# A change to a kernel

A Trainium2 kernel in raw Bass. Each change is traced through the code before it is run; then its result is given, and at the end why.

## The inputs

From the reference program:

~~~python
D_MODEL = 1024
BATCH = 1
SEQ = 1024
DEPTH = 1
CHUNK = 64
HEAD_DIM = 64
N_BRANCH = 4
BRANCH_WIDTH = D_MODEL // N_BRANCH
CONV_WIDTH = 3
SC_WIDTH = BRANCH_WIDTH
SB_HEADS = BRANCH_WIDTH // HEAD_DIM
SB_WIDTH = SB_HEADS * HEAD_DIM
SB_BLOCK = 128
RW_HEADS = BRANCH_WIDTH // HEAD_DIM
RW_WIDTH = RW_HEADS * HEAD_DIM
RW_DECAY_LORA = 64
RW_A_LORA = 64
RW_GATE_LORA = 128
RW_GN_EPS = 64e-5
RW_DECAY_SCALE = math.exp(-0.5)
SG_GROUPS = 4
SG_WIDTH = BRANCH_WIDTH
SG_GROUP_WIDTH = SG_WIDTH // SG_GROUPS
SG_CHUNK = 128
D_FF = ((8 * D_MODEL // 3 + 127) // 128) * 128
RMS_EPS = 1e-6
LN_EPS = 1e-5
SC_OFF = 0
SB_OFF = SC_OFF + 3 * SC_WIDTH
RW_OFF = SB_OFF + 3 * SB_WIDTH
RW_COLS = 3 * RW_WIDTH + RW_DECAY_LORA + RW_A_LORA + RW_GATE_LORA
SG_OFF = RW_OFF + RW_COLS
GATE_OFF = SG_OFF + 2 * SG_WIDTH
IN_COLS = GATE_OFF + N_BRANCH * D_MODEL
D_MIX = D_MODEL
A_HEAD_DIM = 64
A_HEADS = (D_MIX // 2) // A_HEAD_DIM
A_WIDTH = A_HEADS * A_HEAD_DIM
BLOCK = 128
B_HEADS = 8
def setup_inputs(seed=0):
    out = dict(first_inputs(seed))
    for name, value in second_inputs(seed + 1).items():
        if name != "x":
            out[name + "_2"] = value
    return out
def setup_inputs(seed=0):
    import zlib
    import numpy as np
    out = dict(_drawn_inputs(seed))
    spreads = {}
    factors = {'gate_b': 3.707,
     'rw_w2': 4.082,
     'rw_a0': 7.69,
     'rw_k_k': 8.0,
     'rw_k_a': 6.841,
     'rw_gn_g': 7.526,
     'rw_gn_b': 8.0,
     'sg_ln_g': 8.0,
     'sg_ln_b': 8.0,
     'sg_b': 6.434,
     'ffn_norm_g': 2.807,
     'rel_bias_2': 8.0,
     'norm_gain_2': 6.438,
     'a_q_gain_2': 8.0,
     'a_k_gain_2': 8.0,
     'q_c_gain_2': 8.0,
     'kv_c_gain_2': 8.0,
     'qn_gain_2': 8.0,
     'qr_gain_2': 8.0,
     'kn_gain_2': 8.0,
     'kr_gain_2': 8.0}
    for name, (base, spread) in spreads.items():
        noise = np.random.default_rng([zlib.crc32(name.encode()), seed]).standard_normal(out[name].shape)
        drawn = base * np.exp(spread * noise) if base else spread * noise
        out[name] = jnp.asarray(drawn.astype(out[name].dtype))
    for name, factor in factors.items():
        out[name] = (out[name] * factor).astype(out[name].dtype)
    return out
~~~

## The kernel

This version passes the check below. Parts that the changes do not touch are left out, as marked.

~~~python
import itertools
import math
from contextlib import ExitStack
import numpy as np
import concourse.bass as bass
from concourse import mybir
P = 128
T = 1024
D = 1024
KT = D // P
HALF = 512
NB = T // P
BW = 256
BT = BW // P
C = 64
# ... lines 16 to 19 left out
DQK = 96
# ... lines 21 to 25 left out
UNITS = 32
# ... lines 27 to 54 left out
T_UKV = T_IN2 + 24
T_UQ = T_UKV + 1
T_OUT = T_UQ + 2
# ... lines 58 to 76 left out
NORMED = tuple((n, kind, j) for n, (kind, j) in enumerate(LATENT) if kind in "krq")
# ... lines 78 to 98 left out
def block_dmas(t):
    if T_BR <= t < T_WO or t == T_IN2 + IN2_ORDER.index(19) or t == T_UQ:
        return 4
    return 2 if t in (T_UKV, T_UQ + 1) else 1
def loaded_value(t):
    return 16 * sum(block_dmas(s) for s in range(t % 2, t + 1, 2))
def block_columns(t):
    return 768 if T_UQ <= t < T_OUT else 1024
# ... lines 107 to 117 left out
SEMS = (
    "w_split", "prm_clear", "prm_in", "rel_in", "par_in", "h_ready", "x_out", "gate_ready",
    "y_split", "p_ready", "bias_rows", "bias_out", "at_s", "q_split", "kv_split", "pos_in",
# ... lines 121 to 124 left out
    "rk_z", "rk_th", "rk_lora", "rk_sig", "rk_kk1", "rk_square", "rk_ss", "rk_max", "rk_rinv", "rk_cum",
    "rk_exp", "rk_bonus", "rk_bonus_p", "rk_vb", "rk_prep", "rk_xg", "rk_mats", "rk_mats_taken",
    "rk_m_p", "rk_x", "rk_x_added", "rk_tok_t", "rk_tok0", "rk_tok1", "rk_diag", "rk_post", "rk_post0",
    "rk_post1", "rk_chain", "rk_local", "rk_state", "rk_y", "rk_y_sb", "rk_yc", "rk_yc_sb", "rk_yc_sq", "rk_var",
# ... lines 129 to 135 stand in the diff
    "gate_stored0", "gate_stored1", "gate_in0", "gate_in1", "gate_in2", "gate_in3", "x_back0",
    "x_back1", "table_in0", "table_in1", "table_in2", "stored0", "stored1", "pool_own", "act_own", "dve_own",
)
SECOND_USE = {
# ... lines 140 to 146 left out
    "out_halves": ("rk_yc", 2), "mid_in3": ("bias_out", 16), "rope_in0": ("rk_rstd", 2), "rope_in1": ("rk_var", 2),
}
def hybrid_layers(nc, x, mix_norm_g, w_in, gate_b, sc_conv_w, sc_out, sb_out, rw_mu, rw_w0, rw_w2,
# ... lines 150 to 158 left out
    with ExitStack() as ctx:
        base = [-(-nc.sbuf_base // 32) * 32]
        def at(name, shape, dtype, offset):
            return nc.alloc_sbuf_tensor_at(name, shape, dtype, offset=offset)
# ... lines 163 to 178 left out
        q_scaled = fixed("q_scaled", [P, 2])
# ... lines 180 to 194 left out
        W0 = X0 + 32768
        w_raw = at("w_raw", [P, 2, 1024], F32, W0)
        w_hi = at("w_hi", [P, 2, 1024], FR, W0 + 8192)
        w_lo = at("w_lo", [P, 2, 1024], FR, W0 + 16384)
        H0 = W0 + 24576
        h_hi = at("h_hi", [P, KT, T], FR, H0)
        h_lo = at("h_lo", [P, KT, T], FR, H0 + 32768)
        A0 = H0 + 65536
        K = 1024
# ... lines 204 to 251 left out
        rk_t = [at(f"rk_t{ft}", [P] + blocks, F32, o) for ft, o in enumerate((H0 + 44 * K, X0 + 16 * K))]
        rb_t = [at(f"rb_t{ft}", [P] + blocks, F32, o) for ft, o in enumerate((H0 + 48 * K, A0 + 32 * K))]
        nv = [at(f"nv{ft}", [P] + blocks, F32, A0 + o * K) for ft, o in enumerate((36, 52))]
        xa = [at(f"xa{ft}", [P] + blocks, F32, A0 + o * K) for ft, o in enumerate((48, 64))]
        xnv = [at(f"xnv{ft}", [P] + blocks, F32, X0 + o * K) for ft, o in enumerate((8, 12))]
        s_step = [at(f"s_step{ft}", [P, 2, NB, C], F32, A0 + o * K) for ft, o in enumerate((56, 60))]
        s_all = at("s_all", [P, NCH, 2, C], F32, H0 + 24 * K)
# ... lines 259 to 261 left out
        y_rstd = [at(f"y_rstd{ft}", [P, T], F32, H0 + (28, 44)[ft] * K) for ft in range(2)]
        y_hi = [at(f"y_hi{j}", [P, T], FR, H0 + o * K) for j, o in enumerate((0, 36, 16, 20, 4, 8, 28, 44))]
        y_lo = [at(f"y_lo{j}", [P, T], FR, o * K + (A0 if j < 4 else H0))
                for j, o in enumerate((0, 4, 8, 12, 12, 24, 48, 56))]
        gate_in = [at(f"gate_in{n}", [P, T], F32, o) for n, o in enumerate((
            A0 + 24 * K, H0 + 40 * K, A0 + 64 * K, A0 + 28 * K))]
        gate_first = at("gate_first", [P, T], F32, A0 + 36 * K)
        merged = at("merged", [P, 2, T], F32, A0 + 16 * K)
        gated = [at(f"gated{z}", [P, T], F32, H0 + o * K) for z, o in enumerate((52, 32))]
        m_hi = at("m_hi", [P, KT, T], FR, X0)
        m_lo = at("m_lo", [P, KT, T], FR, A0 + 32 * K)
        x_back = at("x_back", [P, 2, T], F32, H0 + 56 * K)
        x_mid = at("x_mid", [P, KT, T], F32, A0)
        first_place = {"B11": H0, "T1": H0 + 16 * K}
        rest = [X0 + 4 * K * n for n in range(8)] + [A0 + 32 * K + 4 * K * n for n in range(7)]
        def quad_place(quad, j):
# ... lines 278 to 280 left out
            return rest[3 * n + j - 1] if j else H0 + 32 * K + 4 * K * n
# ... lines 282 to 284 left out
        w_sum = [at(f"w_sum{z}", [P, HALF], F32, H0 + (52 + 2 * z) * K) for z in range(2)]
        up_raw = [w_raw, at("up_raw1", [P, 2, 1024], F32, H0 + 56 * K)]
        w_more = [tuple(at(f"w_{name}{r}", [P, HALF], FR, A0 + (16 * r + 2 * n) * K) for n, name in enumerate(("hi", "lo")))
# ... lines 288 to 293 left out
        g_tile = [[tuple(at(f"g_{name}{z}_{k}", [P, T], FR, o + (8 * k + 4 * n) * K) for n, name in enumerate(("hi", "lo")))
                   for k in range(4)] for z, o in enumerate((H0, X0))]
        q_2 = at("q_2", [P, 4, T], F32, X0)
        k_2 = at("k_2", [P, 4, T], F32, X0 + 16 * K)
# ... lines 298 to 303 left out
        k_rope = at("k_rope", [P, T], F32, A0 + 60 * K)
# ... lines 305 to 317 left out
        table = at("table", [P, 2, 2, T], F32, H0 + 48 * K)
        buckets = at("buckets", [33, 1152], F32, A0 + 56 * K)
        bias_vec = at("bias_vec", [HEADS_A, 1152], F32, A0 + 48 * K)
        att_s = at("att_s", [P, 4, 2, T], F32, H0)
        att_pt = at("att_pt", [P, 2, 2 * NB, P], F32, H0 + 32 * K)
        cq_hi = at("cq_hi", [P, 2, T], FR, H0 + 20 * K)
        cq_lo = at("cq_lo", [P, 2, T], FR, H0 + 28 * K)
        ckv_hi = at("ckv_hi", [P, 1, T], FR, A0 + 64 * K)
        ckv_lo = at("ckv_lo", [P, 1, T], FR, A0 + 56 * K)
        hsq = at("hsq", [P, 2, T], F32, H0)
# ... lines 328 to 337 stand in the diff
        mix_lo = at("mix_lo", [P, KT, T], FR, A0 + 16 * K)
        x_back2 = at("x_back2", [P, 2, T], F32, H0)
        x_out = at("x_out", [P, 2, T], F32, H0 + 8 * K)
        out_tok = at("out_tok", [P, 2, NB, P], F32, H0 + 16 * K)
        gp = ctx.enter_context(nc.psum_tensor("gp", [P, 2, T], F32))
        sm = ctx.enter_context(nc.psum_tensor("sm", [P, 4, HALF], F32))
        s = {name: ctx.enter_context(nc.semaphore(name)) for name in SEMS}
        past = {name: first for name, (_, first) in SECOND_USE.items()}
        for name, (one, _) in SECOND_USE.items():
# ... lines 347 to 350 left out
        def pcol(name, n=0):
            c = ROWS[name] + n
            return col[:, c:c + 1]
# ... lines 354 to 356 left out
        def weight_dmas(t):
# ... lines 358 to 363 left out
            if t < T_WO:
                return [(w_raw[:, z, 256 * n:256 * n + 256].rearrange("p (k c) -> p k c", k=2),
                         tile(w[0], P * (t - T_BR)))
                        for n, w in enumerate((sc_out, sg_out, sb_out, rw_out))]
# ... lines 368 to 386 left out
            if t < T_OUT:
                def heads(k, h, n, a, b):
                    return w_uq_2[0][P * k:P * k + P].rearrange("p (h c) -> p h c", c=DQK)[:, h:h + n, a:b]
                def place(k, a, b, c):
                    return w_raw[:, z, 384 * k + a:384 * k + b].rearrange("p (h c) -> p h c", c=c)
                if t == T_UQ:
                    return ([(place(k, 0, 256, 32), heads(k, 0, 8, C, DQK)) for k in range(2)]
                            + [(place(k, 256, 384, C), heads(k, 0, 2, 0, C)) for k in range(2)])
                return [(place(k, 0, 384, C), heads(k, 2, 6, 0, C)) for k in range(2)]
            return [(raw_block(z, 8), tile(w_out_2[0], P * (t - T_OUT)))]
        class Waits:
# ... lines 398 to 402 left out
            def after(self, ins):
                ins.then_inc(s[self.own], 1)
# ... lines 405 to 429 left out
        def w_slot(n):
# ... lines 431 to 433 left out
            c = slice(HALF * (r % 2), HALF * (r % 2) + HALF)
            return w_hi[:, r // 2, c], w_lo[:, r // 2, c]
        def w_quad(n):
            p, i = divmod(n, 7)
            raw = up_raw[p % 2]
            return (raw[:, 0, 0:HALF], w_sum[0][:, :], w_sum[1][:, :], raw[:, 1, 0:HALF], raw[:, 0, HALF:1024],
                    raw[:, 1, HALF:1024], w_sum[1][:, :])[i]
# ... lines 441 to 462 left out
        def at_unit(u):
            return u // 8 % 4, BLOCK_ORDER[u % 8]
        def at_place(u):
            return u % 4 if u < UNITS else (0, 3, 2, 1)[u % 4]
        def at_chunks(u):
            before = sum(BLOCK_ORDER[n] // 2 + 1 for n in range(u % 8))
            first = PAIR_CHUNKS * (u // 8) + before
            return [(c, first + c) for c in range(at_unit(u)[1] // 2 + 1)]
        def at_blocks(u, c):
            return [2 * k + hh for k in range(2 * c, min(2 * c + 2, at_unit(u)[1] + 1)) for hh in range(2)]
        def in_tile(n):
# ... lines 474 to 480 stand in the diff
            return gp[:, 1, HALF + P:HALF + 2 * P]
        def at_small(kind, u, hh=None):
            c = 96 + 8 * kind + 2 * (u % 4)
            return small[:, c:c + 2] if hh is None else small[:, c + hh:c + hh + 1]
        @block.sync
        def _(sp):
            wait = Waits(sp, None)
            def load_weights(t):
                if t >= 2:
                    sp.wait_ge(s["w_split"], t - 1)
# ... lines 491 to 497 left out
            rows = [("gate_b", gate_b[0]), ("sc_w", sc_conv_w[0]),
# ... lines 499 to 502 left out
            for name, a in rows:
# ... lines 504 to 511 left out
            for name, a in (("a_q", a_q_gain_2[0]), ("a_k", a_k_gain_2[0]), ("qn", qn_gain_2[0]), ("kn", kn_gain_2[0]),
                            ("qr", qr_gain_2[0]), ("kr", kr_gain_2[0])):
                r, n = ROWS[name], P // a.shape[0]
                sp.dma_start(prm[r:r + 1, 0, :].rearrange("o (n p) -> o n p", n=n),
                             a.rearrange("(o n p) -> o n p", o=1, n=1).to_broadcast([1, n, P // n])) \
# ... lines 517 to 523 left out
            for n, a in enumerate((sg_ln_g[0], sg_ln_b[0])):
# ... lines 525 to 579 left out
            for d in range(KT):
# ... lines 581 to 585 left out
                else:
                    sp.wait_ge(s["w_split"], T_FFN - 1 + d - (KT - 2))
# ... lines 588 to 645 left out
            sp.wait_ge(s["w_split"], T_UKV)
# ... lines 647 to 650 left out
            sp.wait_ge(s["at_s"], 2 * NB)
            load_weights(T_UKV)
            load_weights(T_UQ)
            sp.wait_ge(s["at_s"], 4 * NB)
# ... lines 655 to 667 stand in the diff
                wait("out_taken")
                sp.dma_start(out[0][P * a:P * (a + n), P * d:P * d + P].rearrange("(n p) c -> p n c", p=P),
                             out_tok[:, d % 2, a:a + n]).then_inc(s[f"stored{d % 2}"], 16)
            for d in range(KT):
                if d == 0:
                    sp.wait_ge(s["at_o"], 2 * UNITS)
# ... lines 674 to 686 left out
        def _(pool):
# ... lines 688 to 704 left out
            def split_weights(t):
# ... lines 706 to 716 left out
                pool.tensor_tensor(w_lo[:, t % 2, 0:n], w_raw[:, t % 2, 0:n], w_hi[:, t % 2, 0:n].bitcast(F32),
                                   ALU.subtract).then_inc(s["w_split"], 1)
# ... lines 719 to 749 left out
            def sb_cut(m):
                pool.wait_ge(s["sb_e"], sb_scores_through(m, m // 8))
                qb = m // 2
                for buf, fill in ((sb_sig[:, m % 2], 0.0), (sb_keep, 1.0)):
                    diag = buf[:, :, P * qb:P * qb + P]
                    ins = pool.affine_select(out=diag, in_=diag, pattern=[[0, 2], [-1, P]], compare_op=ALU.is_gt,
                                             fill=fill, base=0, channel_multiplier=1)
                ins.then_inc(s["sb_cut"], 1)
# ... lines 758 to 793 left out
            for ft in range(2):
                ends = small[:, 32 + 16 * ft:48 + 16 * ft].rearrange("p (u q) -> p q u", q=2)
                for q in range(2):
                    ins = pool.tensor_tensor(s_step[ft][:, q], masks[:, 0, :].unsqueeze(1).to_broadcast([P, NB, C]),
                                             ends[:, q].unsqueeze(2).to_broadcast([P, NB, C]), ALU.mult)
                ins.then_inc(s["rk_diag"], 1)
# ... lines 800 to 840 left out
            def pair_sums(p):
                raw = up_raw[p % 2]
                pool.wait_ge(s[f"up_in{p % 2}"], past[f"up_in{p % 2}"] + 32 * (p // 2 + 1))
                pool.tensor_tensor(w_sum[0][:, :], raw[:, 1, 0:HALF], raw[:, 1, HALF:1024], ALU.add) \
                    .then_inc(s["up_sum"], 1)
                pool.wait_ge(s["up_sum"], past["up_sum"] + 4 * p + 1)
                pool.tensor_tensor(w_sum[1][:, :], w_sum[0][:, :], raw[:, 0, 0:HALF], ALU.subtract) \
                    .then_inc(s["up_sum"], 1)
                pool.tensor_tensor(raw[:, 1, 0:HALF], raw[:, 0, 0:HALF], raw[:, 1, 0:HALF], ALU.subtract) \
# ... lines 850 to 879 left out
                split_weights(T_IN2 + 2 + n)
                for k in ((1,), (2,), (3, 4), (5, 6))[n]:
                    accumulate(2, k)
            for t in range(T_IN2 + 6, T_UQ + 1):
# ... lines 884 to 907 stand in the diff
            def split_mix(n):
                k = MIX_ORDER[n]
                z = (z_a, z_b)[k // 4][:, k % 4, :]
                pool.tensor_copy(mix_hi[:, n, :], z).then_inc(s["mix_high"], 1)
                pool.wait_ge(s["mix_high"], n + 1)
# ... lines 913 to 916 left out
            for j in range(4):
                pool.wait_ge(s["at_o_taken"], UNITS + NB * (j + 1))
# ... lines 919 to 923 left out
        def _(pe):
            wait = Waits(pe, None)
            def product(p, weights, rows, hi, lo, k0=0, split=None, low=None, halves=(0, 1), both=False):
                n = len(weights)
                for half in halves:
                    c = slice(HALF * half, HALF * half + HALF)
                    o = slot(p)[0:rows, c]
                    for k, (wh, wl) in enumerate(weights):
# ... lines 932 to 939 left out
            def whole(t, p, hi, lo, split=None, both=False):
                pe.wait_ge(s["w_split"], t + 1)
# ... lines 942 to 945 left out
            def follow(t, p, hi, lo, signal, late=0):
                pe.wait_ge(s["w_split"], t + 1)
                pe.wait_ge(s[f"p_free{p % 2}"], slot_frees(p) - late)
                for k in range(KT):
                    wait(signal)
                    wh, wl = ring(t, P * k, P * k + P)
                    for half in range(2):
                        c = slice(HALF * half, HALF * half + HALF)
# ... lines 954 to 958 left out
            def x_sums(e):
                pe.wait_ge(s["x_acc"], 6 * e + 6)
                pe.wait_ge(s["square"], KT * (e + 1))
                for half in range(2):
                    c = slice(HALF * half, HALF * half + HALF)
# ... lines 964 to 1050 left out
            def sb_scores(m, c):
                qb, ft = divmod(m, 2)
# ... lines 1053 to 1070 left out
            def sb_output(m, c, r):
                qb, ft = divmod(m, 2)
# ... lines 1073 to 1084 left out
            for g in range(32):
                pe.wait_ge(s["w_split"], T_GATE + g + 1)
                if g >= 2:
                    pe.wait_ge(s["gate_ready"], g - 1)
                for half in range(2):
# ... lines 1090 to 1093 left out
                    outputs, turns, scores = sb_pieces(2 * g + half)
# ... lines 1095 to 1214 left out
            def rk_rounds(ft, beside):
                pe.wait_ge(s["rk_mats_taken"], 5 * ft + 3)
                for n in range(1, 6):
# ... lines 1218 to 1228 left out
                    for hh in range(2):
# ... lines 1230 to 1232 left out
                        for u in range(NB):
# ... lines 1234 to 1238 left out
                            for q in range(2):
                                mm = pe.matmul(bank(4 + hh)[part(q), c], m_p[part(q), hh, u, :],
                                               inv_t[ft][part(q), hh, u, :], start=True, stop=True,
                                               skip_group_check=True)
                        mm.then_inc(s["rk_x"], 1)
                    beside(2 * (n - 1) + 1)
            def merge(d, n, halves=(0, 1)):
                t, q = T_BR + d, MERGE_ORDER.index((d, n))
                p = P_BR + q
                if halves[0] == 0:
                    pe.wait_ge(s["w_split"], t + 1)
# ... lines 1250 to 1312 left out
            for ch in range(1, NCH):
# ... lines 1314 to 1323 left out
                for ft in range(2):
                    for hh in range(2):
                        mm = pe.matmul(gp[part(hh), ft, HALF * q + C * u:HALF * q + C * u + C], s_all[part(hh), ch, ft, :],
                                       zr[part(hh), ft, C * ch:C * ch + C], start=False, stop=True,
                                       skip_group_check=True)
# ... lines 1329 to 1352 left out
            def up_product(p, i):
# ... lines 1354 to 1372 left out
                for j in range(4):
# ... lines 1374 to 1377 left out
                    mm = pe.matmul(o, wl, xh[:, :], start=False, stop=(j == 3), skip_group_check=True)
# ... lines 1379 to 1384 left out
            for c in range(6):
                for d in range(KT):
# ... lines 1387 to 1389 left out
                    pe.wait_ge(s["w_split"], t + 1)
# ... lines 1391 to 1393 left out
                    for k in range(n):
# ... lines 1395 to 1399 left out
                        for half in range(2):
                            cols = slice(HALF * half, HALF * half + HALF)
# ... lines 1402 to 1406 left out
            def turn_rope(view, place):
                for half in range(2):
                    c = slice(HALF * half, HALF * half + HALF)
                    mm = pe.matmul(sm[:, place + half, :], rope_turn[:, :], view[:, c], start=True, stop=True)
                mm.then_inc(s["rot"], 1)
            wait("quads")
            for n in range(24):
# ... lines 1414 to 1423 left out
                if 0 <= i < 12:
# ... lines 1425 to 1428 left out
                    for half in range(2):
                        mm = pe.matmul(sm[:, half, :], which[:, :], nsq[:, HALF * half:HALF * half + HALF],
                                       start=(i != 1), stop=(i != 0), skip_group_check=True)
# ... lines 1432 to 1443 left out
                elif i == 16:
                    pe.wait_ge(s["n2_rt"], 11)
                    pe.wait_ge(s["n2_q"], 3)
                    turn_rope(k_rope, 0)
            pe.wait_ge(s["v_taken"], 12)
            pe.wait_ge(s["rot_used"], 1)
            for z in range(2):
                pe.wait_ge(s[f"p_free{z}"], frees_before(P_LATENT))
            pe.wait_ge(s["n2_q"], 11)
            def attention(units, scores, s_buf, pt_buf, v):
# ... lines 1454 to 1467 stand in the diff
                        if r >= 3:
                            pe.wait_ge(s[f"at_pt_copied{(r - 3) % 2}"], (r - 3) // 2 + 1)
                        for n, b in enumerate(at_blocks(u, c)):
                            k, hh = divmod(b, 2)
# ... lines 1472 to 1474 left out
                def output(u):
                    if u >= 1:
                        pe.wait_ge(s["at_o_taken"], u)
                    j, qb = at_unit(u)
                    pe.wait_ge(s["at_root"], u + 1)
                    for hh in range(2):
                        pe.matmul(at_share_place()[C * hh:C * hh + C, :], at_small(2, u, hh).to_broadcast([P, C]),
                                  ident[:, :], start=True, stop=True, skip_group_check=True)
                    for c, r in at_chunks(u):
                        pe.wait_ge(s[f"at_pt_copied{r % 2}"], r // 2 + 1)
                        for b in at_blocks(u, c):
                            k, hh = divmod(b, 2)
                            mm = pe.matmul(at_o_place()[C * hh:C * hh + C, :],
                                           v[:, k, C * (2 * j + hh):C * (2 * j + hh) + C], pt_buf[:, u % 2, b, :],
                                           start=(k == 0), stop=(k == qb), skip_group_check=True)
# ... lines 1490 to 1492 left out
                for u in units:
                    turn(u)
                    if u + 3 in units:
                        z(u + 3)
# ... lines 1497 to 1506 stand in the diff
            def latent(n):
                kind, j = LATENT[n]
                p = P_LATENT + n
                if kind == "r":
                    pe.wait_ge(s["w_split"], T_UQ + 1)
                    pe.wait_ge(s["q_split"], 2)
                elif kind == "q" and j:
                    pe.wait_ge(s["w_split"], T_UQ + 2)
                pe.wait_ge(s[f"p_free{p % 2}"], frees_before(p))
                if kind == "t":
                    pe.wait_ge(s["n2_q"], 11 + 5 + j)
                    for half in range(2):
                        c = slice(HALF * half, HALF * half + HALF)
                        mm = pe.matmul(gp[:, p % 2, c], rope_turn[:, :], q_rope[j][:, c], start=True, stop=True)
                elif kind == "k":
                    mm = product(p, [ring(T_UKV, P * j, P * j + P)], P, ckv_hi, ckv_lo)
                elif kind == "v":
                    wh, wl = ring(T_UKV, HALF, 2 * HALF)
                    for half in range(2):
                        o, c = gp[:, p % 2, HALF * half:HALF * half + HALF], slice(P * (2 * j + half), P * (2 * j + half) + P)
# ... lines 1527 to 1529 left out
                else:
                    t, c = (T_UQ, P * j) if kind == "r" else (T_UQ, 256) if j == 0 else (T_UQ + 1, P * (j - 1))
                    mm = product(p, [ring(t, 384 * k + c, 384 * k + c + P) for k in range(2)], P, cq_hi, cq_lo)
                mm.then_inc(s["p_ready"], 1)
            def head_sums(i):
                kind = NORMED[i][1]
                pe.wait_ge(s["hn_sq"], i + 1)
                if i >= 2:
                    pe.wait_ge(s["hn_rt"], i - 1)
# ... lines 1539 to 1541 left out
                mm.then_inc(s["hn_ss"], 1)
            done = 0
            for n in range(len(LATENT) + 1):
                if n < len(LATENT):
                    latent(n)
                if done < len(NORMED) and NORMED[done][0] < n - (NORMED[done][1] == "k"):
                    head_sums(done)
                    done += 1
# ... lines 1550 to 1563 stand in the diff
                pe.wait_ge(s[f"p_free{p % 2}"], frees_before(p) + 1)
                if d >= 2:
                    wait("out_taken")
                for n in range(NB):
                    mm = pe.transpose(sm[:, 2 * (d % 2) + n // 4, P * (n % 4):P * (n % 4) + P],
# ... lines 1569 to 1579 left out
            for d in range(KT):
                t, p = T_OUT + d, P_OUT + d
                pe.wait_ge(s["w_split"], t + 1)
# ... lines 1583 to 1595 left out
        def _(act):
# ... lines 1597 to 1599 left out
            def x_high(k, gain):
                act.activation(h_hi[:, k, :], x_mid[:, k, :], ACT.Copy, scale=gain).then_inc(s["high"], 1)
# ... lines 1602 to 1613 left out
            for q in range(NB // 2):
                act.wait_ge(x_landed(2 * q), 32 if q else 48)
                for n in range(2 * q, 2 * q + 2):
                    ins = act.activation(squares[:, n % 2, :], x_tok[:, n, :], ACT.Square, accum_out=tok_ss[:, n:n + 1])
                wait.after(ins)
# ... lines 1619 to 1622 left out
            for i in range(16):
                half, k = divmod(i, KT)
                wait("h_ready")
                act.activation(h_hi[:, k, HALF * half:HALF * half + HALF], sm[:, i % 4, :], ACT.Copy,
                               scale=pcol("mix_g", k)).then_inc(s["high"], 1)
# ... lines 1628 to 1671 left out
            for step in range(64):
                if step % 2:
                    gate(step // 2)
                outputs, turns, scores = sb_pieces(step)
# ... lines 1676 to 1691 left out
            def sigmoids(ft):
                act.wait_ge(s["rk_lora"], ft + 1)
                act.activation(rk_f[ft][:, :], sm[:, 0:2, :].rearrange("p a b -> p (a b)"), ACT.Sigmoid,
                               bias=pcol("w0", ft)).then_inc(s["rk_sig"], 1)
                act.activation(rk_a[ft][:, :], sm[:, 2:4, :].rearrange("p a b -> p (a b)"), ACT.Sigmoid,
                               bias=pcol("a0", ft)).then_inc(s["rk_sig"], 1)
# ... lines 1698 to 1786 left out
            def quad_high(quad, j, src, gain=1.0):
                act.activation(x_quad[quad, j][0][:, :], src, ACT.Copy, scale=gain).then_inc(s["xs_high"], 1)
# ... lines 1789 to 1919 left out
            for n in range(24):
# ... lines 1921 to 1932 left out
                if 0 <= i < 12:
                    act.wait_ge(s["n2_ss"], i + 1)
                    if i >= 2:
                        act.wait_ge(s["n2_q"], i - 1)
# ... lines 1937 to 1967 left out
            act.wait_ge(s["rot_used"], 1)
            act.copy(ckv_hi[:, 0, :], c_kv[:, :]).then_inc(s["c_high"], 1)
            attention(range(UNITS), att_s, att_pt)
            act.wait_ge(s["at_o"], UNITS)
            for k in range(2):
                act.copy(cq_hi[:, k, :], c_q[:, k, :]).then_inc(s["c_high"], 1)
            def head_root(i):
                act.wait_ge(s["hn_ss"], i + 1)
                if i >= 2:
                    act.wait_ge(s["n2_q"], 11 + i - 1)
                root_of(hrt[:, i % 2, :], pair(i % 2), 32 if NORMED[i][1] == "r" else C, "hn_rt")
            at = {n: i for i, (n, _, _) in enumerate(NORMED)}
            for n in range(len(LATENT) + 1):
# ... lines 1981 to 1989 left out
                if n in at:
                    i = at[n]
                    act.wait_ge(s[f"p_free{p % 2}"], frees_before(p) + 1)
                    if i >= 2:
                        act.wait_ge(s["hn_ss"], i - 1)
                    act.activation(hsq[:, i % 2, :], raw_tile(*LATENT[n]), ACT.Square).then_inc(s["hn_sq"], 1)
# ... lines 1996 to 2011 left out
        def _(dve):
# ... lines 2013 to 2046 left out
            wait.after(dve.tensor_scalar(a_q_scaled[:, :], pcol("a_q"), -0.125, None, ALU.mult))
# ... lines 2048 to 2053 left out
            for n, name in enumerate(("qn", "qr")):
                wait.after(dve.tensor_scalar(q_scaled[:, n:n + 1], pcol(name), -DQK ** -0.5, None, ALU.mult))
# ... lines 2056 to 2063 left out
            for tt in range(NB):
                ins = dve.bn_stats(stats[:, tt, :], v_sg[:, tt, :])
            wait.after(ins)
            for tt in range(NB):
                ins = dve.bn_aggr(mean_var[:, tt, :], stats[:, tt, :])
            wait.after(ins)
# ... lines 2070 to 2072 left out
            for tt in range(NB):
                ins = dve.tensor_scalar(v_sg[:, tt, :], v_sg[:, tt, :], mean_var[:, tt, 0:1],
                                        small[:, 24 + tt:25 + tt], ALU.subtract, ALU.mult)
            wait.after(ins)
# ... lines 2077 to 2086 left out
            def gate_mixed(b):
# ... lines 2088 to 2091 left out
                wait.after(dve.tensor_tensor(mixed, mixed, sg_bias_t[:, ft, :].unsqueeze(1).to_broadcast([P, 4, P]),
# ... lines 2093 to 2096 left out
            for n in range(2):
# ... lines 2098 to 2104 left out
                wait.after(dve.tensor_scalar(acc, cx, pcol("sc_w", 4 + n), None, ALU.mult))
# ... lines 2106 to 2109 left out
                ins = dve.tensor_tensor(y_a[:, n, :], y_a[:, n, :], acc, ALU.mult)
                gate_mixed(2 + n)
            ins.then_inc(s["sc_done"], 1)
            for m in range(PAIRS):
                w = P * (m // 2 + 1)
                wait("sb_cut")
                for hh in range(2):
                    ins = dve.tensor_tensor_scan(sb_run[:, hh, 0:w][:, ::-1], sb_keep[:, hh, 0:w][:, ::-1],
                                                 ones_row[:, 0:w], 1.0, ALU.mult, ALU.mult)
                ins.then_inc(s["sb_run"], 1)
# ... lines 2120 to 2139 left out
            def prep_decay(ft):
# ... lines 2141 to 2144 left out
                wait.after(dve.tensor_scalar(rk_b[ft][:, :], rk_a[ft][:, :], pcol("k_a", ft), k_a_rest[:, ft:ft + 1],
# ... lines 2146 to 2148 left out
            def prep_keys(ft):
# ... lines 2150 to 2156 left out
                dve.scalar_tensor_tensor(e, zq, pcol("r_k", ft), zk, ALU.mult, ALU.mult).then_inc(s["rk_bonus"], 1)
# ... lines 2158 to 2296 left out
            def normed(ft):
                dve.wait_ge(s["rk_rstd"], ft + 1)
                wait.after(dve.tensor_tensor(yc[ft], yc[ft], y_rstd[ft][:, :], ALU.mult))
                wait.after(dve.scalar_tensor_tensor(yc[ft], yc[ft], pcol("gn_g", ft), rk_vb[ft], ALU.mult, ALU.add))
# ... lines 2301 to 2316 left out
            def quad_low(quad, j, src, gain=None):
                dve.wait_ge(s["xs_high"], past["xs_high"] + next(made))
                hi, lo = x_quad[quad, j]
                if gain is None:
                    ins = dve.tensor_tensor(lo[:, :], src, hi[:, :].bitcast(F32), ALU.subtract)
                else:
                    ins = dve.scalar_tensor_tensor(lo[:, :], src, gain, hi[:, :].bitcast(F32), ALU.mult, ALU.subtract)
                ins.then_inc(s["x_split"], 1)
# ... lines 2325 to 2459 left out
            def n2_normed(i):
                dve.wait_ge(s["n2_rt"], i)
                tiles = ([(c_q[:, k, :], pcol("q_c", k)) for k in range(2)] if i == 1
                         else [(c_kv[:, :], pcol("kv_c"))] if i == 2 else [(k_rope[:, :], pcol("kr"))] if i == 3
                         else [(q_2[:, i - 4, :], a_q_scaled[:, :])] if i < 8 else [(k_2[:, i - 8, :], pcol("a_k"))])
                for t, gain in tiles:
                    ins = dve.scalar_tensor_tensor(t, t, gain, nrt[:, :], ALU.mult, ALU.mult)
                ins.then_inc(s["n2_q"], 1)
            def add_rope(view, place, tmp):
                wait("rot")
                dve.tensor_tensor(tmp, sm[:, place:place + 2, :].rearrange("p a b -> p (a b)"), sin_t[:, :], ALU.mult)
                dve.tensor_tensor(view, view, cos_t[:, :], ALU.mult).then_inc(s["rope_mid"], 1)
                wait("rope_mid")
                dve.tensor_tensor(view, view, tmp, ALU.add).then_inc(s["rot_used"], 1)
            dve.wait_ge(s["root"], 2)
            for n in range(24):
# ... lines 2476 to 2496 left out
                elif 6 <= n < 10:
                    dve.wait_ge(s["root"], 3)
                    for k in range(2 * n - 12, 2 * n - 10):
                        dve.scalar_tensor_tensor(x_mid[:, k, :], x_mid[:, k, :], pcol("fin_g", k), fin_scale[:, :],
# ... lines 2501 to 2516 left out
                elif n == 17:
                    dve.wait_ge(s["sines"], 2)
                    dve.wait_ge(s["n2_q"], 3)
                    add_rope(k_rope[:, :], 0, k_tmp[:, :])
            def attention(units, table_of, s_buf, pt_buf, gate, step, beside=lambda u: None):
                def scores(u, hh):
                    w = P * (at_unit(u)[1] + 1)
                    dve.wait_ge(s["at_z"], 2 * u + hh + 1)
                    tab = table_of(u, hh)
                    dve.tensor_tensor_reduce(
                        out=s_buf[:, at_place(u), hh, 0:w],
                        in0=sm[:, 2 * hh:2 * hh + 2, :].rearrange("p a b -> p (a b)")[:, 0:w],
                        in1=tab[:, T - w:T], scale=1.0, scalar=3e38, op0=ALU.add, op1=ALU.min,
                        accum_out=at_small(0, u, hh)).then_inc(s["at_s"], 1)
                def roots(u):
                    dve.wait_ge(s["at_p"], 2 * (u + 1))
                    dve.reciprocal(at_small(2, u), at_small(1, u)).then_inc(s["at_root"], 1)
                for u in units[0:3]:
                    for hh in range(2):
                        scores(u, hh)
# ... lines 2537 to 2539 left out
                for u in units:
# ... lines 2541 to 2547 left out
                    if u + 3 in units:
                        scores(u + 3, 0)
                    if u + 2 in units:
                        roots(u + 2)
                    if u + 3 in units:
                        scores(u + 3, 1)
                    dve.wait_ge(s["at_o"], u + 1)
                    j, qb = at_unit(u)
                    z = gate[:, j, P * qb:P * qb + P]
# ... lines 2557 to 2559 left out
            def bias_table(u, hh):
                j = at_unit(u)[0]
# ... lines 2562 to 2564 left out
            dve.wait_ge(s["c_high"], 1)
            dve.tensor_tensor(ckv_lo[:, 0, :], c_kv[:, :], ckv_hi[:, 0, :].bitcast(F32), ALU.subtract) \
                .then_inc(s["kv_split"], 1)
            attention(range(UNITS), bias_table, att_s, att_pt, z_a, -1)
            def c_low(k):
                dve.wait_ge(s["c_high"], k + 2)
                dve.tensor_tensor(cq_lo[:, k, :], c_q[:, k, :], cq_hi[:, k, :].bitcast(F32), ALU.subtract) \
                    .then_inc(s["q_split"], 1)
            def head_normed(i):
                n, kind, j = NORMED[i]
                raw = raw_tile(kind, j)
                dve.wait_ge(s["hn_rt"], i + 1)
                if kind == "r":
# ... lines 2578 to 2591 stand in the diff
            def cos_part(j):
                dve.tensor_tensor(q_rope[j][:, :], q_rope[j][:, :], cos_t[:, :], ALU.mult).then_inc(s["rope_mid"], 1)
            at = {n: i for i, (n, _, _) in enumerate(NORMED)}
            for n in range(len(LATENT)):
                if n < len(LATENT):
# ... lines 2597 to 2603 left out
                    if kind == "t":
                        if j:
                            dve.wait_ge(s["rot_used"], 2)
# ... lines 2607 to 2618 left out
            def late_heads(u):
                if u == UNITS:
# ... lines 2621 to 2623 left out
                elif u == UNITS + 1:
                    head_normed(9)
                else:
                    dve.wait_ge(s["n2_q"], 11 + len(NORMED))
            attention(range(UNITS, 2 * UNITS), lambda u, hh: causal, att_s, att_pt, z_b, 1, late_heads)
            for d in range(KT):
# ... lines 2630 to 2638 left out
                for half in range(2):
                    c = slice(HALF * half, HALF * half + HALF)
# ... lines 2641 to 2677 left out
~~~

## The check

Each version is built for the chip and then run in the instruction-level simulator with its race detector on. The run must end, and the outputs must be finite and agree with the reference within bounds. A version can fail by a data race, a semaphore race, a deadlock, NaN or inf, wrong values, a read of memory that it has not written, or a refusal by the build. The simulator fills memory that was never written with NaN and refuses most reads of bytes that still belong to an earlier tile.

## Change 1, to the kernel above

~~~diff
--- before.py
+++ after.py
@@ -129,7 +129,7 @@
     "rk_var_ln", "rk_rstd", "rk_g", "rk_y_done",
     "g_split", "h_split", "bias_p", "n2_sq", "n2_ss", "n2_q", "at_z", "at_o_taken", "at_o",
     "at_p", "at_pt", "at_root", "at_half_gated", "rot", "sines",
-    "hn_sq", "hn_ss", "rot_used", "rope_mid", "hn_rt", "mix_high", "c_high", "tiles",
+    "hn_sq", "hn_ss", "rot_used", "rope_mid", "hn_rt", "mix_high", "c_high",
     "out_t", "w_high", "root", "high", "x_turned", "tok_root", "x_scaled", "sc_done", "sg_var", "sg_root",
     "sb_e", "sb_p", "c_first", "silu", "g_raw", "g_high", "angles", "x_normed", "p_free0", "p_free1",
     "x_acc", "scaled", "m_split", "conv_mid", "n2_rt", "mix_split", "w_loaded0", "w_loaded1", "x_in0", "x_in1",
@@ -328,10 +328,10 @@
         hrt = at("hrt", [P, 2, T], F32, H0 + 8 * K)
         rope_tmp = at("rope_tmp", [P, T], F32, A0 + 64 * K)
         k_tmp = at("k_tmp", [P, T], F32, A0 + 64 * K)
-        q_rope = [at(f"q_rope{j}", [P, T], F32, o) for j, o in enumerate((H0 + 36 * K, W0 + 4 * K))]
+        q_rope = [at(f"q_rope{j}", [P, T], F32, o) for j, o in enumerate((A0 + 48 * K, A0 + 52 * K))]
         k_tile = at("k_tile", [P, 4, 2, T], F32, X0)
-        q_tile = [at(f"q_tile{j}", [P, 2, T], F32, o + 8 * K * (j % 2))
-                  for j, o in enumerate((H0 + 48 * K, H0 + 48 * K, A0 + 48 * K, A0 + 48 * K))]
+        q_swap = [k_tile[:, 1 + 2 * j, 1, :] for j in range(2)]
+        q_tile = [at(f"q_tile{j}", [P, T], F32, H0 + (48 + 4 * j) * K) for j in range(4)]
         v_b = at("v_b", [P, NB, 512], F32, A0)
         causal = ones_row
         mix_hi = at("mix_hi", [P, KT, T], FR, X0)
@@ -474,7 +474,7 @@
             return (c_q[:, n, :] if n < 2 else c_kv[:, :] if n == 2 else k_rope[:, :] if n == 3
                     else q_2[:, n - 4, :] if n < 8 else k_2[:, n - 8, :] if n < 12 else vt_2[:, n - 12, :])
         def raw_tile(kind, j):
-            return (k_tile[:, j, 0, :] if kind == "k" else q_rope[j][:, :] if kind == "r" else q_tile[j][:, 0, :])
+            return (k_tile[:, j, 0, :] if kind == "k" else q_rope[j][:, :] if kind == "r" else q_tile[j][:, :])
         def at_o_place():
             return gp[:, 1, HALF:HALF + P]
         def at_share_place():
@@ -655,13 +655,9 @@
             load_table(3, table[:, 0])
             load_weights(T_UQ + 1)
             for j in range(2):
-                sp.wait_ge(s["n2_q"], 11 + 6 + 2 * j + 2)
                 sp.wait_ge(s["rot_used"], 2 + j)
-                for r in range(4):
-                    a = (C, 32)[r % 2]
-                    sp.dma_start(q_tile[2 * j + r // 2][a:a + 32, r % 2, :], q_rope[j][32 * r:32 * r + 32, :]) \
-                        .then_inc(s[f"rope_in{j}"], 16)
-            sp.wait_ge(s["rope_in1"], past["rope_in1"] + 64)
+                for a in (0, C):
+                    sp.dma_start(q_swap[j][a:a + C, :], q_rope[j][C - a:P - a, :]).then_inc(s[f"rope_in{j}"], 16)
             load_weights(T_OUT)
             load_weights(T_OUT + 1)
             def store_out(d, a, n):
@@ -884,24 +880,7 @@
                 split_weights(t)
             pool.wait_ge(s["at_s"], 2 * UNITS)
             pool.wait_ge(s["w_split"], T_UQ + 1)
-            def k_roped(hh, rows):
-                pool.tensor_copy(k_tile[rows, :, hh, :],
-                                 k_rope[rows, :].unsqueeze(1).to_broadcast([32, 4, T])).then_inc(s["tiles"], 1)
-            k_roped(1, slice(32, C))
-            pool.wait_ge(s["tiles"], 1)
-            pool.memset(k_tile[0:32, :, 1, :], 0.0).then_inc(s["tiles"], 1)
-            pool.wait_ge(s["q_split"], 2)
-            for j in range(3):
-                pool.wait_ge(s["tiles"], 2 + j)
-                pool.memset(q_tile[j][0:32, 1, :], 0.0).then_inc(s["tiles"], 1)
             split_weights(T_UQ + 1)
-            pool.wait_ge(s["w_split"], T_UQ + 2)
-            pool.wait_ge(s["tiles"], 5)
-            pool.wait_ge(s["n2_q"], 11 + 4)
-            k_roped(0, slice(C, C + 32))
-            pool.wait_ge(s["tiles"], 6)
-            pool.memset(q_tile[3][0:32, 1, :], 0.0).then_inc(s["tiles"], 1)
-            pool.wait_ge(s["tiles"], 7)
             wait.after(pool.memset(causal[:, :], 0.0))
             pool.affine_select(out=causal[:, :], in_=causal[:, :], pattern=[[-1, T]], compare_op=ALU.is_ge,
                                fill=-NEG, base=T - P, channel_multiplier=1).then_inc(s["causal"], 1)
@@ -1454,14 +1433,7 @@
                 def z(u):
                     if u >= 1:
                         pe.wait_ge(s["at_s"], 2 * u)
-                    j, qb = at_unit(u)
-                    w = P * (qb + 1)
-                    for a in range(0, w, HALF):
-                        m = min(HALF, w - a)
-                        for hh in range(2):
-                            mm = scores(j, hh, qb, sm[:, 2 * hh + a // HALF, 0:m], a, m)
-                            if a + m == w:
-                                mm.then_inc(s["at_z"], 1)
+                    scores(*at_unit(u))
                 def turn(u):
                     pe.wait_ge(s["at_p"], 2 * (u + 1))
                     for c, r in at_chunks(u):
@@ -1497,10 +1469,16 @@
                     output(u)
                 pe.wait_ge(s["at_s"], 2 * (units[-1] + 1))
                 pe.wait_ge(s["at_o_taken"], units[-1] + 1)
-            def scores_a(j, hh, qb, o, a, m):
-                rows = slice(C * hh, C * hh + C)
-                return pe.matmul(o, q_2[rows, j, T - P * qb - P:T - P * qb], k_2[rows, j, a:a + m],
-                                 start=True, stop=True)
+            def scores_a(j, qb):
+                w = P * (qb + 1)
+                for a in range(0, w, HALF):
+                    m = min(HALF, w - a)
+                    for hh in range(2):
+                        rows = slice(C * hh, C * hh + C)
+                        mm = pe.matmul(sm[:, 2 * hh + a // HALF, 0:m], q_2[rows, j, T - P * qb - P:T - P * qb],
+                                       k_2[rows, j, a:a + m], start=True, stop=True)
+                        if a + m == w:
+                            mm.then_inc(s["at_z"], 1)
             attention(range(UNITS), scores_a, att_s, att_pt, v_2)
             pe.wait_ge(s["kv_split"], 1)
             pe.wait_ge(s["w_split"], T_UKV + 1)
@@ -1550,14 +1528,28 @@
             for z in range(2):
                 pe.wait_ge(s[f"p_free{z}"], frees_before(P_OUT))
             pe.wait_ge(s["hn_rt"], len(NORMED))
-            pe.wait_ge(s["rope_in0"], past["rope_in0"] + 64)
-            def scores_b(j, hh, qb, o, a, m):
-                rows = slice(0, P if hh else DQK)
+            pe.wait_ge(s["rope_in0"], past["rope_in0"] + 32)
+            def scores_b(j, qb):
                 if j >= 2:
-                    pe.wait_ge(s["rope_in1"], past["rope_in1"] + 64)
-                return pe.matmul(o, q_tile[j][rows, hh, P * qb:P * qb + P], k_tile[rows, j, hh, a:a + m],
-                                 start=True, stop=True)
-            pe.wait_ge(s["tiles"], 7)
+                    pe.wait_ge(s["rope_in1"], past["rope_in1"] + 32)
+                w = P * (qb + 1)
+                q = slice(P * qb, P * qb + P)
+                for a in range(0, w, HALF):
+                    m = min(HALF, w - a)
+                    for hh in range(2):
+                        rows = slice(C * hh, C * hh + C)
+                        pe.matmul(sm[:, 2 * hh + a // HALF, 0:m], q_tile[j][rows, q], k_tile[rows, j, 0, a:a + m],
+                                  start=True, stop=False, skip_group_check=True)
+                cut = HALF if w > HALF else w // 2
+                for n, (a, b) in enumerate(((0, cut), (cut, w))):
+                    for hh in range(2):
+                        g = (2 * (j % 2) + hh + 2 * n) % 4
+                        rows = slice(32 * g, 32 * g + 32)
+                        mm = pe.matmul(sm[:, 2 * hh + a // HALF, a % HALF:a % HALF + b - a],
+                                       (q_rope[j // 2][:, :], q_swap[j // 2])[n][rows, q], k_rope[rows, a:b],
+                                       start=False, stop=True, skip_group_check=True)
+                        if n:
+                            mm.then_inc(s["at_z"], 1)
             attention(range(UNITS, 2 * UNITS), scores_b, att_s, att_pt, v_b)
             def turn_out(d):
                 p = P_OUT + d
@@ -2578,14 +2570,8 @@
                     dve.scalar_tensor_tensor(raw, raw, q_scaled[:, 1:2], hrt[:, i % 2, :],
                                              ALU.mult, ALU.mult).then_inc(s["n2_q"], 1)
                     return
-                if (kind, j) == ("q", 3):
-                    dve.wait_ge(s["tiles"], 6)
-                tile, gain = (k_tile[:, j], pcol("kn")) if kind == "k" else (q_tile[j], q_scaled[:, 0:1])
-                for hh in range(2):
-                    rows = slice(C * hh, C * hh + C)
-                    ins = dve.scalar_tensor_tensor(tile[rows, hh, :], raw[rows, :], gain[rows, :],
-                                                   hrt[rows, i % 2, :], ALU.mult, ALU.mult)
-                ins.then_inc(s["n2_q"], 1)
+                gain = pcol("kn") if kind == "k" else q_scaled[:, 0:1]
+                dve.scalar_tensor_tensor(raw, raw, gain, hrt[:, i % 2, :], ALU.mult, ALU.mult).then_inc(s["n2_q"], 1)
             def q_roped(j):
                 wait("rope_mid")
                 dve.tensor_tensor(q_rope[j][:, :], q_rope[j][:, :], rope_tmp[:, :], ALU.add).then_inc(s["rot_used"], 1)
~~~

### Trace

1. The diff, hunk by hunk.
 - SEMS loses `"tiles"`.
 - `q_rope` moves to A0+48K and A0+52K. `q_swap[j]` is a view of `k_tile[:, 1 + 2 * j, 1, :]`. `q_tile` becomes four [P, T] tiles at H0+48K to H0+64K.
 - `raw_tile` indexes `q_tile[j]` in two dimensions.
 - SP: the `n2_q` wait goes, four 32-row DMAs per j become two 64-row DMAs, and the `rope_in1` wait before `load_weights(T_OUT)` goes.
 - Pool: the copies and memsets on `tiles` go.
 - PE: `z(u)` calls `scores(*at_unit(u))`, `scores_a` takes over the loop, and `scores_b` makes 64-row products plus 32-row products into `sm`. The `rope_in` limits become 32.
 - DVE: `head_normed` normalizes in place.

2. Does `q_rope` in A0+48K..56K meet live data? `bias_vec` sits at A0+48K and holds 4.5 KiB, but it belongs to the bias making before the first attention. `mix_lo` ends at A0+48K, `ckv_lo` starts at 56K and `k_rope` at 60K. The place of `c_q` is left out. If it lies there, PE waits `q_split` 2 before the "r" product, so the last read of `c_q` precedes the first write of `q_rope`.

3. Where does `q_swap` lie? `k_tile` has 8 KiB per j, so `q_swap[0]` is X0+12K..16K and `q_swap[1]` is X0+28K..32K. Those bytes held `q_2[:, 3]` and `k_2[:, 3]`, read by the first attention. The "r" products come after that attention on PE, and `rot_used` 2 comes after those products. The other writers of `k_tile[:, :, 1]` were the removed Pool copy and memset and the old `head_normed`, which now writes only `k_tile[:, j, 0]`. The later owner is `mix_hi`, written by `split_mix` with Pool waiting `at_o_taken` of UNITS + NB*(j+1). How j picks its blocks is partly left out. `q_swap[0]` is last read at j=1 and `q_swap[1]` at j=3, the same life as the `k_tile` parts beside them.

4. `q_tile` fills 48K, 52K, 56K and 60K of H0, exactly the 16 KiB of `table` and of the two old tiles. `table` is last read by the scores of the first attention, before the latents. `att_pt` ends at H0+48K. No overlap.

5. Is the swap right? For a=0, rows 0..63 get `q_rope` rows 64..127; for a=64, rows 64..127 get rows 0..63. So group g of `q_swap` holds group (g+2)%4 of `q_rope`. The removed DMAs sent rows 32r to tile 2j + r//2, half r%2, so tile j, half hh wants group 2*(j%2)+hh. With n=0, g is that group. With n=1, j=1, hh=1, g = (2+1+2)%4 = 1, and `q_swap` group 1 is `q_rope` group 3, as wanted.

6. Does `k_rope` hold one key in all four groups? `kr` is repeated P // 32 = 4 times in the parameter rows, `block_dmas` gives four DMAs for IN2 block 19, and the old copies read groups 1 and 2 for different heads. The product's own lines are left out; the printed ones agree with four copies.

7. Columns and counts. w=128: cut=64, pieces (0,64) and (64,128), both in bank 2*hh. w=512: cut=256. w=640: cut=512, second piece 128 wide in bank 2*hh+1 at offset 0. w=1024: two pieces of 512. Every column gets one 64-row product with `start=True` and one 32-row product with `start=False`. The first clears its bank's bits and sets them, so the second adds. The increments sit on n=1, hh=0 then hh=1, two per unit, matching DVE's `2 * u + hh + 1`. MATMULs complete in program order, so the n=0 piece has landed too.

8. Are normalized tiles ordered before PE reads them, now that SP no longer waits for `n2_q` 19 and 21? `head_root(9)` waits `n2_q` ≥ 11+9-1 = 19, and PE waits `hn_rt` = 10, so heads 0..7 are covered: by the old counts four "k", two "r", q0 and q1. `q_tile[2]` is first read at u=48 and `q_tile[3]` at u=56. DVE runs `head_normed(9)` at u=33, then at u=34 waits `n2_q` ≥ 21 before `scores(35, 0)`. PE's `z(48)` waits `at_s` ≥ 96, later than that. The removed wait was redundant.

9. `q_rope` itself: `rot_used` 1 is `k_rope`, 2 is `q_roped(0)`, 3 is `q_roped(1)`. SP waits 2 and 3, then two DMAs add 32. PE waits `past` + 32 for `rope_in0` before any score, and for `rope_in1` when j >= 2. Waiting for the full sum avoids the partial-count trap. `k_rope` was covered by PE's `rot_used` 1, and the old `q_tile[3]` no longer overwrites it.

10. Removed waits. `rope_in1` before `load_weights(T_OUT)` protected `q_rope[1]` at W0+4K, now moved out of `w_raw`. Pool now reaches `split_weights(T_UQ + 1)` earlier; its waits on slot readers are inside left-out lines, and the dropped `q_split` and `tiles` waits did not signal PE reads of T_UKV weights. The `causal` memset also moves earlier, behind `at_s` 2*UNITS; the scan reads of `ones_row` are in the first layer. No printed line still uses `tiles`.

11. Operand legality. Both 32-row operands start at 32*g, including 96. The Trainium skill's tensor page lists 0/32/64/96 as row positions. Operands are F32 SBUF, outputs at most 512 columns in one bank. The in-place DVE op has full 128-partition operands.

12. Do PE writes collide? For w ≤ 512 groups g and g+2 write one bank of `sm` back to back, and after the 64-row products group 1 writes bank 2 while rows 64..127 may still drain there. The Trainium skill's PSUM page says different row tiles must not access one bank at the same time, and it measured PSUM_COLLISION. This is a real hazard on silicon. Yet PE is one queue whose matmuls start and complete in program order, so no cross-engine pair is unordered. The error arises only if the check models concurrent row tiles, which nothing printed shows.

13. Weighing. Semaphores count out, no wait lost its producer, and places and head mapping agree. The riskiest new access is the 32-row accumulation: its data order closes by `rope_in` + 32 and PE program order, while the row-tile sharing of a bank stays open as a possible bank conflict, with a start at partition 96 the second doubt. The forecast is a pass with moderate confidence.

Verdict before the run: it passes the check (chance of passing: 60 in 100).

### Result

The version failed with a data race.

~~~text
PsumBankConflict: PSUM bank conflict (core 0): PE WRITE(sm) and the earlier PE WRITE(sm) both use PSUM bank 4, partitions 0-31, and nothing orders them: the earlier instruction is PE instruction #10998 and engine PE is only synchronized with PE instructions through #10995. PSUM collision: two Tensor Engine matmuls from different row tiles (stationary operands at SBUF partitions 0 and 64, tiling mode 32x128) write the same PSUM bank quadrant (partitions 0-127 and 0-127) without ordering. The PE array runs different row tiles of one tiling mode concurrently; on trn2 this is NRT error 1004 (PSUM_COLLISION) at 4 or more fp32 columns per matmul and silently wrong sums at 1-2 columns.
Prior Instruction I-14959 :  PE Matmult out=[dt.float32@sm_set:[[2048, 128], [1, 64]]] in=[dt.float32@k_rope_268_set:[[1024, 32], [1, 64]], dt.float32@q_rope0_290_set:[[1024, 32], [1, 128]]] start_tensor_calc=False stop_tensor_calc=True tile_size=(32, 128) tile_position=(0, 0) 
Current Instruction I-14961 :  PE Matmult out=[dt.float32@sm_set+64:[[2048, 128], [1, 64]]] in=[dt.float32@k_rope_268_set+65600:[[1024, 32], [1, 64]], dt.float32@k_tile_292_set+527360:[[8192, 32], [1, 128]]] start_tensor_calc=False stop_tensor_calc=True tile_size=(32, 128) tile_position=(64, 0)  update:S[at_z]++1
~~~

## Trying a fix

Step 12 found this fault. Instructions I-14959 and I-14961 are head 0's two pieces of a 128-column unit, in row tiles 0 and 64; with `cut = w // 2` both write bank 4. Each piece needs its own bank, so a unit within `HALF` gets one piece.

~~~diff
--- before.py
+++ after.py
@@ -1541,6 +1541,6 @@
                         pe.matmul(sm[:, 2 * hh + a // HALF, 0:m], q_tile[j][rows, q], k_tile[rows, j, 0, a:a + m],
                                   start=True, stop=False, skip_group_check=True)
-                cut = HALF if w > HALF else w // 2
-                for n, (a, b) in enumerate(((0, cut), (cut, w))):
+                pieces = [(a, min(a + HALF, w)) for a in range(0, w, HALF)]
+                for n, (a, b) in enumerate(pieces):
                     for hh in range(2):
                         g = (2 * (j % 2) + hh + 2 * n) % 4
@@ -1549,5 +1549,5 @@
                                        (q_rope[j // 2][:, :], q_swap[j // 2])[n][rows, q], k_rope[rows, a:b],
                                        start=False, stop=True, skip_group_check=True)
-                        if n:
+                        if b == w:
                             mm.then_inc(s["at_z"], 1)
             attention(range(UNITS, 2 * UNITS), scores_b, att_s, att_pt, v_b)
~~~

Up to 512 columns each head has one 32-row product, in bank 2*hh; above that, the second piece has its own bank 2*hh+1. No two 32-row tiles share a bank. The test `b == w` still gives two `at_z` increments per unit, head 0 first. The message did not object to the 64-row product before the 32-row one. The remaining risk is a later owner of `k_rope` or `q_rope`, now read until the last unit, in lines left out. Chance of passing: 83 in 100.

The patched version passed the check.

The run confirms the piece list and the test `b == w` together; it was not a run on a chip. This cures the fault: a unit of up to 512 columns has one 32-row product per head. It gives up the cut into two pieces per head there, and those units no longer read `q_swap`. The forecast's "No two 32-row tiles share a bank" holds within one unit. Later units write the same banks from other row tiles, and there `pe.wait_ge(s["at_s"], 2 * u)` in `z(u)` orders them after the earlier unit's writes, which DVE has by then read.

## Why change 1 failed

The rule that decides is on the Trainium skill's PSUM page: software must synchronize different row tiles that write one bank, and disjoint columns of a bank quadrant do not help. In the passing kernel `rows = slice(0, P if hh else DQK)` started every operand of `scores_b` at partition 0. A chip would be harmed: the page measured error 1004 at four or more fp32 columns, and each 32-row write had at least 64.

The trace in hindsight. Step 12 found the pair and let it go: "The error arises only if the check models concurrent row tiles, which nothing printed shows". It assumed that program order on PE orders the PSUM writes. Yet it had just cited the page that leaves the synchronization of row tiles to software and that measured the collision. The tensor page also has row tiles start about 4 ns apart, so completion in order does not keep their writes apart. Step 7's finding that `w` = 128 puts both pieces in one bank, with step 12's groups g and g+2, was enough to forecast a failure.

Step 12 is also loose in "back to back": the hh=1, n=0 product lies between the two. Its second worry, a 64-row product followed by a 32-row one, crosses tiling modes. The message speaks of one mode; the patched version keeps that sequence and passed the simulator, and no run on a chip is shown. Step 13 repeats the misjudgement by leaving the conflict as a residual doubt.

To carry over. When a matmul is cut into 32-row pieces at different start partitions, list the bank of each piece at the smallest and largest width. Two row tiles of one mode in one bank quadrant need, for example, a synchronizing wait, an explicit drain or separate banks, since PE program order is not enough.
